# A change to a kernel

A Trainium2 kernel in raw Bass. Each change is traced through the code before it is run; then its result is given, and at the end why.

## The inputs

From the reference program:

~~~python
D_MODEL = 1024
BATCH = 1
SEQ = 512
DEPTH = 1
DEC_BATCH = 1
DEC_SEQ = 32
PAST_LEN = 1024
CHUNK = 64
N_META = 16
CONV_CH = 512
CONV_WIDTH = 31
SB_HEADS = 8
SB_HEAD_DIM = 64
SB_WIDTH = SB_HEADS * SB_HEAD_DIM
MIX_WIDTH = CONV_CH + SB_WIDTH
IN_WIDTH = 2 * CONV_CH + 3 * SB_WIDTH
Q_BLOCK = 128
N_GROUPS = 4
EXPERTS_PER_GROUP = 8
N_EXPERTS = N_GROUPS * EXPERTS_PER_GROUP
TOP_K = 2
D_EXPERT = 256
EPS = 1e-6
kernel_name = 'hymba_conformer_stickbreak_hmoe_stream'
_drawn_inputs = setup_inputs
def setup_inputs(seed: int = 0) -> dict:
    key = jax.random.key(seed)
    ks = jax.random.split(key, 24)
    f32 = jnp.float32
    nrm = lambda k, shape, s: jax.random.normal(k, shape, f32) * s
    return {
        'x_prompt': nrm(ks[0], (BATCH, SEQ, D_MODEL), 1.0),
        'x_sample': nrm(ks[1], (DEC_BATCH, DEC_SEQ, D_MODEL), 1.0),
        'cache_k': nrm(ks[2], (DEPTH, DEC_BATCH, PAST_LEN, SB_HEADS, SB_HEAD_DIM), 1.0),
        'cache_v': nrm(ks[3], (DEPTH, DEC_BATCH, PAST_LEN, SB_HEADS, SB_HEAD_DIM), 1.0),
        'cache_conv': nrm(ks[4], (DEPTH, DEC_BATCH, CONV_WIDTH - 1, CONV_CH), 0.5),
        'meta_tokens': nrm(ks[5], (N_META, D_MODEL), 1.0),
        'g_mix': 1.0 + nrm(ks[6], (DEPTH, D_MODEL), 0.02),
        'w_in': nrm(ks[7], (DEPTH, D_MODEL, IN_WIDTH), D_MODEL ** -0.5),
        'conv_w': nrm(ks[8], (DEPTH, CONV_WIDTH, CONV_CH), CONV_WIDTH ** -0.5),
        'conv_b': nrm(ks[9], (DEPTH, CONV_CH), 0.02),
        'conv_ln_g': 1.0 + nrm(ks[10], (DEPTH, CONV_CH), 0.02),
        'conv_ln_b': nrm(ks[11], (DEPTH, CONV_CH), 0.02),
        'g_sb': 1.0 + nrm(ks[12], (DEPTH, SB_WIDTH), 0.02),
        'w_out': nrm(ks[13], (DEPTH, MIX_WIDTH, D_MODEL), MIX_WIDTH ** -0.5),
        'g_ffn': 1.0 + nrm(ks[14], (DEPTH, D_MODEL), 0.02),
        'w_router_group': nrm(ks[15], (DEPTH, D_MODEL, N_GROUPS), D_MODEL ** -0.5),
        'b_router_group': nrm(ks[16], (DEPTH, N_GROUPS), 0.01),
        'w_router_expert': nrm(ks[17], (DEPTH, D_MODEL, N_EXPERTS), D_MODEL ** -0.5),
        'b_router_expert': nrm(ks[18], (DEPTH, N_EXPERTS), 0.01),
        'w_expert_in': nrm(ks[19], (DEPTH, N_EXPERTS, D_MODEL, 2 * D_EXPERT), D_MODEL ** -0.5),
        'w_expert_out': nrm(ks[20], (DEPTH, N_EXPERTS, D_EXPERT, D_MODEL), D_EXPERT ** -0.5),
        'g_final': 1.0 + nrm(ks[21], (D_MODEL,), 0.02),
    }
def setup_inputs(seed=0):
    import zlib
    import numpy as np
    out = dict(_drawn_inputs(seed))
    spreads = {}
    factors = {'conv_ln_b': 3.663,
     'g_ffn': 2.726,
     'b_router_group': 8.0,
     'b_router_expert': 4.091,
     'g_final': 2.749}
    for name, (base, spread) in spreads.items():
        noise = np.random.default_rng([zlib.crc32(name.encode()), seed]).standard_normal(out[name].shape)
        drawn = base * np.exp(spread * noise) if base else spread * noise
        out[name] = __import__('jax').numpy.asarray(drawn.astype(out[name].dtype))
    for name, factor in factors.items():
        out[name] = (out[name] * factor).astype(out[name].dtype)
    return out
~~~

## The kernel

This version passes the check below. Parts that the changes do not touch are left out, as marked.

~~~python
from contextlib import ExitStack
import concourse.bass as bass
from concourse import mybir
ALU = mybir.AluOpType
ACT = mybir.ActivationFunctionType
AX = mybir.AxisListType
F32 = mybir.dt.float32
BF16 = mybir.dt.bfloat16
I32 = mybir.dt.int32
U32 = mybir.dt.uint32
P = 128
D = 1024
KD = D // P
CC = 512
NI = CC // P
HEADS, HD = 8, 64
META, SEQ, TS, PAST = 16, 512, 32, 1024
TP = META + SEQ
S0 = TP + 16
COLS = S0 + TS
HALF = COLS // 2
ROWS = [P, P, P, P, COLS - 4 * P]
NC = len(ROWS)
TAPS = 31
HIST = TAPS - 1
UW = HIST + TP + HIST + TS
US = HIST + TP
EPS = 1e-6
NEG = -1.0e30
ZCLAMP = 30.0
NG, EPG, NE, FE = 4, 8, 32, 256
TILE = 64
NTILE = COLS // TILE
BIGF = 65536.0
PAIRS = NE // 2
RING = 3
LN_VAR, LN_ROOT = 4, 7
WSLOTS = 6
def build(nc, x_prompt, x_sample, cache_k, cache_v, cache_conv, meta, g_mix, w_in, conv_w, conv_b,
          ln_g, ln_b, g_sb, w_out, g_ffn, w_rg, b_rg, w_re, b_re, w_ei, w_eo, g_fin,
          y_p, y_s, nk_p, nv_p, ncv_p, nk_s, nv_s, ncv_s):
    with ExitStack() as ctx:
        def sb(name, shape, dt=F32):
            return ctx.enter_context(nc.sbuf_tensor(name, shape, dt))
        def sem(name):
            return ctx.enter_context(nc.semaphore(name))
        ps = ctx.enter_context(nc.psum_tensor("ps", [P, 8, 512], F32))
# ... lines 48 to 58 left out
        ident = sb("ident", [P, P])
# ... lines 60 to 68 left out
        stat_o = sb("stat_o", [P, NC * HEADS])
        nhalf = sb("nhalf", [P, 1])
        valid = sb("valid", [P, NC])
        mixt = ht
        qt = qk[:, 0:NI, :]
        kt = qk[:, NI:2 * NI, :]
        h2t = qk
# ... lines 76 to 78 left out
        def part(lo, n):
            return big[:, lo:lo + n]
# ... lines 81 to 108 left out
        wi = [t[:, 0:4096].rearrange("p (k n) -> p k n", k=KD) for t in slots]
        wo = [t[:, 4096:6144].rearrange("p (k n) -> p k n", k=2) for t in slots]
        xg = [cw[:, 1024 * b:1024 * b + 1024] for b in range(3)]
        yg = [cw[:, 3072 + 1024 * b:4096 + 1024 * b] for b in range(3)]
        rest = lowf[:, 12288:14256]
        xt = [t.rearrange("p (k t) -> p k t", k=KD) for t in (cw[:, 6144:7168], cw[:, 7168:8192], rest[:, 0:1024])]
        sil = [rest[:, 1024 + 128 * b:1152 + 128 * b].rearrange("p (k t) -> p k t", k=2) for b in range(2)]
        act2 = [rest[:, 1280 + 128 * b:1408 + 128 * b].rearrange("p (k t) -> p k t", k=2) for b in range(2)]
        tab = rest[:, 1536:1536 + 4 * PAIRS].rearrange("p (g f) -> p g f", f=4)
        idx = [rest[:, 1600 + b:1601 + b].bitcast(I32) for b in range(3)]
        oidx = [rest[:, 1604 + b:1605 + b].bitcast(I32) for b in range(3)]
        gat = [rest[:, 1608 + b:1609 + b] for b in range(3)]
        fill = cw[:, 0:576]
        def rt(lo, n):
            return cw[:, 1024 + lo:1024 + lo + n]
        lg = rt(0, NC * 36).rearrange("p (c n) -> p c n", c=NC)
# ... lines 125 to 130 left out
        io32 = rt(1792, NE)
        io4 = rt(1824, NG)
        colid = rt(1832, NC)
        bias36 = rt(1840, 36)
        gex = rt(1880, NC * NG)
        og = rt(1904, NC * NG)
        ent = [rt(1936 + 20 * b, 20).rearrange("p (c f) -> p c f", f=4) for b in range(2)]
# ... lines 138 to 141 left out
        cnt = sb("cnt", [1, NE + 1], I32)
# ... lines 143 to 147 left out
        h2_dram = nc.dram_tensor("h2_dram", (COLS, D), F32, kind="Internal").ap()
        tab_dram = nc.dram_tensor("tab_dram", (COLS * NE, 4), F32, kind="Internal").ap()
        y_dram = nc.dram_tensor("y_dram", (2 * COLS, D), F32, kind="Internal").ap()
# ... lines 151 to 159 left out
        router_loaded = sem("router_loaded")
        wi_loaded = [sem(f"wi_loaded{q}") for q in range(2 * RING)]
# ... lines 162 to 210 left out
        res_done = sem("res_done")
# ... lines 212 to 224 left out
        ent_ready = sem("ent_ready")
# ... lines 226 to 230 left out
        pe_passed = sem("pe_passed")
        pool_passed = sem("pool_passed")
        idx_ready = sem("idx_ready")
        oidx_ready = sem("oidx_ready")
        gathered = [sem(f"gathered{b}") for b in range(3)]
        xg_turned = sem("xg_turned")
        xt_ready = sem("xt_ready")
        gu_done = sem("gu_done")
        sil_ready = sem("sil_ready")
        act_ready = sem("act_ready")
        y_done = sem("y_done")
        yg_ready = sem("yg_ready")
        scattered = [sem(f"scattered{b}") for b in range(3)]
        y_loaded = [sem(f"y_loaded{c}") for c in range(NC)]
        gfn_loaded = sem("gfn_loaded")
        sum_ready = sem("sum_ready")
        ssq3_ready = sem("ssq3_ready")
# ... lines 248 to 253 left out
        N_CONST = 18
# ... lines 255 to 266 left out
        NS = len(steps)
        sums = [sum(not st["last"] for st in steps[:s + 1]) for s in range(NS)]
        unit_bank = lambda unit: 6 + unit if unit < 2 else 4 + unit % 2
        block = ctx.enter_context(nc.Block())
        def pair_loop(eng, step, tail=0):
            for g in range(RING):
                step(g, g, 0)
            rounds = (PAIRS - tail) // RING
            with eng.Fori(1, rounds) as n:
                for s in range(RING):
                    step(n * RING + s, s, n)
            for g in range(rounds * RING, PAIRS):
                step(g, g % RING, g // RING)
        def peeled(g):
            return isinstance(g, int)
        @block.sync
        def _(sp):
            xp = x_prompt[0]
            sp.dma_start(x[0:META, 0, :], meta).then_inc(x_loaded[0], 16)
# ... lines 286 to 336 left out
            sp.wait_ge(small_stored, 16 * 8)
            sp.dma_start(wrt[:, :, 0:NG], w_rg[0].rearrange("(k p) n -> p k n", p=P)).then_inc(router_loaded, 16)
            sp.dma_start(wrt[:, :, NG:], w_re[0].rearrange("(k p) n -> p k n", p=P)).then_inc(router_loaded, 16)
            sp.dma_start(gff, g_ffn[0:1].broadcast_to([P, D])).then_inc(router_loaded, 16)
            def load_pair(g, s, n):
                for half in range(2):
                    q = 2 * s + half
                    if not peeled(g) or g >= RING:
                        sp.wait_ge(y_done, g - RING + 1)
                    e = bass.ds(g * 2 + half, 1)
                    sp.dma_start(wi[q], w_ei[0, e].rearrange("a (k p) n -> p (a k) n", p=P)).then_inc(wi_loaded[q], 16)
                    sp.dma_start(wo[q], w_eo[0, e].rearrange("a (k p) n -> p (a k) n", p=P)).then_inc(wo_loaded[q], 16)
            for g in range(2):
                load_pair(g, g, 0)
            sp.wait_ge(res_done, NC)
            sp.dma_start(bias36[:, 0:NG], b_rg[0:1].broadcast_to([P, NG])).then_inc(router_loaded, 16)
            sp.dma_start(bias36[:, NG:], b_re[0:1].broadcast_to([P, NE])).then_inc(router_loaded, 16)
            for c in range(NC):
                sp.wait_ge(h2_ready, c + 1)
                sp.dma_start(h2_dram[P * c:P * c + ROWS[c], :], h2[c % 2][0:ROWS[c], :]).then_inc(h2_stored[c % 2], 16)
            sp.wait_ge(ent_ready, 1)
            sp.wait_ge(h2_stored[0], 16 * 3)
            sp.wait_ge(h2_stored[1], 16 * 2)
            load_pair(2, 2, 0)
            sp.wait_ge(tab_stored, 16 * 2 * NC)
            for half in range(2):
                sp.dma_start(tab[TILE * half:TILE * half + TILE], tab_dram[0:TILE * NE, :].rearrange(
                    "(s h g) f -> h s g f", h=2, g=PAIRS)[half]).then_inc(tab_loaded, 16)
            with sp.Fori(1, PAIRS // RING) as n:
                for s in range(RING):
                    load_pair(n * RING + s, s, n)
            for g in range(PAIRS // RING * RING, PAIRS):
                load_pair(g, g % RING, g // RING)
            sp.wait_ge(y_done, PAIRS)
            sp.dma_start(gfn, g_fin.rearrange("(a d) -> a d", a=1).broadcast_to([P, D])).then_inc(gfn_loaded, 16)
            for b in range(3):
                sp.wait_ge(scattered[b], 16 * len(range(b, PAIRS, 3)))
            for c in range(NC):
                for k, dst in enumerate((y0[c], y1[c])):
                    lo = k * COLS + P * c
                    if c < 4:
                        sp.dma_start(dst, y_dram[lo:lo + P, :]).then_inc(y_loaded[c], 16)
                    else:
                        sp.dma_start(dst[0:16, :], y_dram[lo:lo + 16, :]).then_inc(y_loaded[c], 16)
                        sp.dma_start(dst[32:64, :], y_dram[lo + 32:lo + 64, :]).then_inc(y_loaded[c], 16)
            for c in range(NC):
                sp.wait_ge(yo_ready, c + 1)
# ... lines 384 to 392 left out
        def _(pool):
            done = [0]
            def const(ins):
                done[0] += 1
                ins.then_inc(const_ready, 1)
            def settled():
                pool.wait_ge(const_ready, done[0])
# ... lines 400 to 412 left out
            def keep(t, op, mult, fill=0.0):
                const(pool.affine_select(out=t, in_=t, pattern=[[-mult, P]], compare_op=op, fill=fill,
                                         base=0, channel_multiplier=mult))
# ... lines 416 to 423 left out
            def root(t):
                roots[0] += 1
                pool.wait_ge(var_ready, roots[0])
                pool.tensor_tensor(t, t, nhalf[0:t.shape[0], :].broadcast_to(list(t.shape)), ALU.pow).then_inc(rstd_ready, 1)
# ... lines 428 to 459 left out
            for c in range(NC):
                root(stat[0:ROWS[c], 32 + c:33 + c])
            pool.wait_ge(res_done, NC)
            pool.memset(fill, BIGF).then_inc(zero_ready, 1)
            pool.iota(io32, [[1, NE]], base=0, channel_multiplier=0, allow_small_or_imprecise_dtypes=True).then_inc(zero_ready, 1)
            pool.iota(ecol, [[1, PAIRS], [PAIRS, 2]], base=0, channel_multiplier=0, allow_small_or_imprecise_dtypes=True).then_inc(zero_ready, 1)
            pool.iota(io4, [[1, NG]], base=0, channel_multiplier=0, allow_small_or_imprecise_dtypes=True).then_inc(zero_ready, 1)
            pool.iota(colid, [[P, NC]], base=0, channel_multiplier=1, allow_small_or_imprecise_dtypes=True).then_inc(zero_ready, 1)
            pool.memset(lg[:, 4, :], 0.0).then_inc(zero_ready, 1)
            pool.memset(ent[0], 0.0).then_inc(zero_ready, 1)
            pool.memset(ent[1], 0.0).then_inc(zero_ready, 1)
            pool.wait_ge(zero_ready, 1)
            pool.dma_start(tab_dram.rearrange("(p r) f -> p (r f)", p=P), fill).then_inc(tab_filled, 16)
            pool.wait_ge(tab_filled, 16)
            pool.wait_ge(ent_ready, 1)
            for k in range(2):
                for c in range(NC):
                    w = ROWS[c]
                    pool.indirect_dma_start(
                        out=tab_dram, out_offset=bass.IndirectOffsetOnAxis(ap=adr[k][0:w, c:c + 1].bitcast(U32), axis=0),
                        in_=ent[k][0:w, c, :], in_offset=None, bounds_check=COLS * NE - 1,
                        oob_is_err=False).then_inc(tab_stored, 16)
            pool.wait_ge(tab_loaded, 16 * 2)
            pool.wait_ge(h2_stored[0], 16 * 3)
            pool.wait_ge(h2_stored[1], 16 * 2)
            pool.memset(cw[:, 0:3072], 0.0).then_inc(pool_chain, 1)
            pool.wait_ge(pool_chain, 3)
            def gather(g, s, n):
                g1 = bass.ds(g, 1)
                if not peeled(g) or g >= RING:
                    pool.wait_ge(yg_ready, g - RING + 1)
                if not peeled(g) or g >= RING:
                    pool.wait_ge(xg_turned, g - RING + 1)
                pool.tensor_copy(idx[s], tab[:, g1, 0:1].rearrange("p a f -> p (a f)")).then_inc(idx_ready, 1)
                pool.tensor_copy(gat[s], tab[:, g1, 2:3].rearrange("p a f -> p (a f)")).then_inc(idx_ready, 1)
                pool.wait_ge(idx_ready, g * 2 + 2)
                pool.sem_inc(pool_passed, 1)
                pool.indirect_dma_start(
                    out=xg[s], out_offset=None, in_=h2_dram,
                    in_offset=bass.IndirectOffsetOnAxis(ap=idx[s].bitcast(U32), axis=0),
                    bounds_check=COLS - 1, oob_is_err=False).then_inc(gathered[s], 16)
            def scatter(g, s, n):
                if not peeled(g) or g >= RING:
                    pool.wait_ge(scattered[s], n * 16)
                pool.tensor_copy(oidx[s], tab[:, bass.ds(g, 1), 1:2].rearrange("p a f -> p (a f)")).then_inc(oidx_ready, 1)
                pool.wait_ge(oidx_ready, g + 1)
                pool.wait_ge(yg_ready, g + 1)
                pool.sem_inc(pool_passed, 1)
                pool.indirect_dma_start(
                    out=y_dram, out_offset=bass.IndirectOffsetOnAxis(ap=oidx[s].bitcast(U32), axis=0),
                    in_=yg[s], in_offset=None, bounds_check=2 * COLS - 1,
                    oob_is_err=False).then_inc(scattered[s], 16)
            def step(g, s, n):
                if not peeled(g) or g >= RING:
                    scatter(g - RING, s, n - 1)
                gather(g, s, n)
            pair_loop(pool, step)
            for g in range(PAIRS - RING, PAIRS):
                scatter(g, g % RING, g // RING)
            for c in range(NC):
                w = ROWS[c]
                pool.wait_ge(y_loaded[c], 32 if c < 4 else 64)
                pool.tensor_tensor(y0[c][0:w, :], y0[c][0:w, :], y1[c][0:w, :], ALU.add).then_inc(y01_ready, 1)
                if c >= 1:
# ... lines 524 to 526 left out
        def _(pe):
            pe.wait_ge(const_ready, N_CONST)
            pe.wait_ge(vec_loaded, 16 * 5)
            pe.transpose(ps[:, 4, 0:24], vecrow[0:24, :], ident[0:24, 0:24]).then_inc(small_turned, 1)
            def turn_input(c):
                w = ROWS[c]
                pe.wait_ge(h_ready, c + 1)
                if c >= 2:
                    pe.wait_ge(ht_ready, c - 1)
                pt = ps[:, 2 * (c % 2):2 * (c % 2) + 2, :].rearrange("p b (k t) -> p (b k) t", t=P)
                for k in range(KD):
                    mm = pe.transpose(pt[:, k, 0:w], h1[c % 2][0:w, P * k:P * k + P], ident[0:w, 0:w])
                mm.then_inc(h_turned, 1)
            def values(c):
                if c == 0:
                    pe.wait_ge(wv_loaded, 16)
                    pe.wait_ge(small_ready, 3)
                if c >= 2:
                    pe.wait_ge(v_ready, c - 1)
                w = ROWS[c]
                pe.wait_ge(ht_ready, c + 1)
                for k in range(KD):
                    mm = pe.matmul(ps[0:w, 4 + c % 2, :], ht[:, k, P * c:P * c + w], wv[:, k, :],
                                   start=k == 0, stop=k == KD - 1)
                mm.then_inc(v_done, 1)
# ... lines 552 to 669 left out
            def variance():
                pe.wait_ge(devsq_ready, NI)
                for half in range(2):
                    for i in range(NI):
                        mm = pe.matmul(ps[:, 4 + half, 0:HALF], nones[:, :],
                                       lnsq[:, i, HALF * half:HALF * half + HALF],
                                       start=i == 0, stop=i == NI - 1)
                mm.then_inc(var_done, 1)
# ... lines 678 to 714 left out
            def project(c):
                w = ROWS[c]
                if c >= 2:
                    pe.wait_ge(x2_ready, c - 1)
                for n in range(2):
                    for k in range(KD):
                        mm = pe.matmul(ps[0:w, 4 + 2 * (c % 2) + n, :], mixt[:, k, P * c:P * c + w],
                                       wout[:, k, 512 * n:512 * n + 512], start=k == 0, stop=k == KD - 1)
                mm.then_inc(res_done, 1)
            def turn_h2(c):
                w = ROWS[c]
                pe.wait_ge(h2_ready, c + 1)
                if c >= 1:
                    pe.wait_ge(h2t_ready, c)
                else:
                    pe.wait_ge(co_ready, 2)
                pt = ps[:, 0:2, :].rearrange("p b (k t) -> p (b k) t", t=P)
                for k in range(KD):
                    mm = pe.transpose(pt[:, k, 0:w], h2[c % 2][0:w, P * k:P * k + P], ident[0:w, 0:w])
                mm.then_inc(h2_turned, 1)
            def logits(c):
                if c == 0:
                    pe.wait_ge(router_loaded, 16 * 3)
                    pe.wait_ge(mixb_ready, NC)
                w = ROWS[c]
                pe.wait_ge(h2t_ready, c + 1)
                for k in range(KD):
                    mm = pe.matmul(ps[0:w, 2, 36 * c:36 * c + 36], h2t[:, k, P * c:P * c + w], wrt[:, k, :],
                                   start=k == 0, stop=k == KD - 1, skip_group_check=True)
                mm.then_inc(logit_done, 1)
# ... lines 745 to 764 left out
            def turn(g, s, n):
                pe.wait_ge(gathered[s], n * 16 + 16)
                if not peeled(g) or g >= 1:
                    pe.wait_ge(xt_ready, g)
                for k in range(KD):
                    mm = pe.transpose(ps[:, k // 4, P * (k % 4):P * (k % 4) + P], xg[s][:, P * k:P * k + P], ident[:, :])
                mm.then_inc(xg_turned, 1)
            def gate_up(g, s, n, half):
# ... lines 773 to 778 left out
                for m in range(4):
                    for k in range(KD):
                        mm = pe.matmul(ps[:, 2 + half, TILE * m:TILE * m + TILE], wi[q][:, k, P * m:P * m + P],
                                       xt[s][:, k, TILE * half:TILE * half + TILE],
                                       start=k == 0, stop=k == KD - 1, skip_group_check=True)
                mm.then_inc(gu_done, 1)
            def down(g, s, n):
                for half in range(2):
                    pe.wait_ge(wo_loaded[2 * s + half], n * 16 + 16)
                pe.wait_ge(act_ready, g * 2 + 2)
                if not peeled(g) or g >= 1:
                    pe.wait_ge(yg_ready, g)
                for m in range(2):
                    for k in range(2):
                        for half in range(2):
                            mm = pe.matmul(ps[TILE * half:TILE * half + TILE, 4 + m, :], act2[half][:, k, :],
                                           wo[2 * s + half][:, k, 512 * m:512 * m + 512], start=k == 0, stop=k == 1,
                                           skip_group_check=True)
                mm.then_inc(y_done, 1)
            def step(g, s, n):
                if not (peeled(g) and g == PAIRS - 1):
                    turn(g + 1, (s + 1) % RING, n if s + 1 < RING else n + 1)
                gate_up(g, s, n, 0)
                if not (peeled(g) and g == 0):
                    down(g - 1, (s - 1) % RING, n if s > 0 else n - 1)
                gate_up(g, s, n, 1)
            pe.wait_ge(ent_ready, 1)
            turn(0, 0, 0)
            pair_loop(pe, step, tail=1)
            down(PAIRS - 1, (PAIRS - 1) % RING, (PAIRS - 1) // RING)
        @block.scalar
        def _(act):
            def square_sum(out, src, acc):
                return act.activation(out, src, ACT.Square, accum_out=acc)
            def sumsq_input(c):
                w = ROWS[c]
                act.wait_ge(x_loaded[c], 32 if c in (0, 4) else 16)
                if c >= 1:
                    act.wait_ge(ssq_ready, c)
                square_sum(sq1[0:w, :], x[0:w, c, :], stat[0:w, c:c + 1]).then_inc(ssq_ready, 1)
            def copy_v(c):
                w = ROWS[c]
                act.wait_ge(v_done, c + 1)
                act.copy(v[0:w, c, :], ps[0:w, 4 + c % 2, :]).then_inc(v_ready, 1)
# ... lines 823 to 837 left out
            for i in range(NI):
                act.wait_ge(proj_done, 9 + 2 * i)
                act.activation(kt[:, i, :].rearrange("p (a t) -> p a t", a=2), ps[:, 0:2, 0:HALF], ACT.Copy).then_inc(qk_done, 1)
                act.wait_ge(proj_done, 10 + 2 * i)
                act.activation(qt[:, i, :].rearrange("p (a t) -> p a t", a=2), ps[:, 2:4, 0:HALF], ACT.Copy,
# ... lines 843 to 847 left out
            def weights(s):
                st = steps[s]
                (r0, r1), n = st["rows"], st["n"]
                act.wait_ge(zr_ready, s + 1)
                if s >= 3:
                    act.wait_ge(av_done, s - 2)
                act.activation(wt[s % 3][r0:r1, 0:n], ps[r0:r1, s % 4, 0:n], ACT.Exp).then_inc(w_ready, 1)
# ... lines 855 to 888 left out
            def copy_h2t(c):
                w = ROWS[c]
                act.wait_ge(h2_turned, c + 1)
                act.copy(h2t[:, :, P * c:P * c + w],
                         ps[:, 0:2, :].rearrange("p b (k t) -> p (b k) t", t=P)[:, :, 0:w]).then_inc(h2t_ready, 1)
# ... lines 894 to 907 left out
            def silu(g, half):
                act.wait_ge(gu_done, g * 2 + half + 1)
                if not peeled(g) or g >= 1:
                    act.wait_ge(act_ready, g * 2 + half - 1)
                act.activation(sil[half], ps[:, 2 + half, 0:2 * TILE].rearrange("p (k t) -> p k t", k=2),
                               ACT.Silu).then_inc(sil_ready, 1)
            def gated_rows(g, s, n):
                act.wait_ge(y_done, g + 1)
                if not peeled(g) or g >= RING:
                    act.wait_ge(scattered[s], n * 16)
                act.activation(yg[s].rearrange("p (m n) -> p m n", m=2), ps[:, 4:6, :],
                               ACT.Copy, scale=gat[s]).then_inc(yg_ready, 1)
            def step(g, s, n):
                silu(g, 0)
                if not (peeled(g) and g == 0):
                    gated_rows(g - 1, (s - 1) % RING, n if s > 0 else n - 1)
                silu(g, 1)
            pair_loop(act, step, tail=1)
            gated_rows(PAIRS - 1, (PAIRS - 1) % RING, (PAIRS - 1) // RING)
            for c in range(NC):
                w = ROWS[c]
                act.wait_ge(sum_ready, c + 1)
                if c >= 1:
# ... lines 931 to 933 left out
        def _(dve):
            chain = [0]
            rooted = [0]
            def halves(t):
                return t.rearrange("p (a t) -> p a t", a=2)
            def link(ins):
                chain[0] += 1
                ins.then_inc(dve_chain, 1)
                dve.wait_ge(dve_chain, chain[0])
            def rstd(dst, src, scale):
                dve.tensor_scalar(dst, src, scale, EPS, ALU.mult, ALU.add).then_inc(var_ready, 1)
                rooted[0] += 1
                dve.wait_ge(rstd_ready, rooted[0])
            def scale_input(c):
                w = ROWS[c]
                dve.wait_ge(ssq_ready, c + 1)
                rstd(stat[0:w, 24 + c:25 + c], stat[0:w, c:c + 1], 1.0 / D)
                if c >= 2:
                    dve.wait_ge(h_turned, c - 1)
                dve.tensor_scalar(h1[c % 2][0:w, :], x[0:w, c, :], stat[0:w, 24 + c:25 + c], None,
                                  ALU.mult).then_inc(h_ready, 1)
            def copy_ht(c):
                w = ROWS[c]
                dve.wait_ge(h_turned, c + 1)
                pt = ps[:, 2 * (c % 2):2 * (c % 2) + 2, :].rearrange("p b (k t) -> p (b k) t", t=P)
                dve.tensor_tensor(ht[:, :, P * c:P * c + w], pt[:, :, 0:w],
                                  vt[:, 0:KD].unsqueeze(2).broadcast_to([P, KD, w]), ALU.mult).then_inc(ht_ready, 1)
            scale_input(0)
            scale_input(1)
# ... lines 963 to 967 left out
            CW = UW - HIST
            def tap(i, j):
                if j == 0:
                    link(dve.tensor_scalar(conv[:, i, :], u[:, i, 0:CW], cwt[:, i, 0:1], None, ALU.mult))
                else:
                    link(dve.scalar_tensor_tensor(conv[:, i, :], u[:, i, j:j + CW], cwt[:, i, j:j + 1],
                                                  conv[:, i, :], ALU.mult, ALU.add))
                if j == TAPS - 1:
                    for dst, src in ((yc[:, i, 0:TP], conv[:, i, 0:TP]), (yc[:, i, S0:COLS], conv[:, i, US:US + TS])):
                        dve.tensor_scalar(dst, src, vt[:, 8 + i:9 + i], None, ALU.add).then_inc(yc_ready, 1)
# ... lines 978 to 989 left out
            def deviations():
                dve.wait_ge(mean_done, 1)
                dve.wait_ge(yc_ready, 2 * NI)
                for i in range(NI):
                    dve.scalar_tensor_tensor(halves(yc[:, i, :]), ps[:, 4:6, 0:HALF], 1.0 / CC,
                                             halves(yc[:, i, :]), ALU.mult, ALU.add).then_inc(dev_ready, 1)
            def variances():
                dve.wait_ge(var_done, 1)
                dve.tensor_scalar(halves(lnv), ps[:, 4:6, 0:HALF], -1.0 / CC, EPS, ALU.mult, ALU.add).then_inc(lnv_ready, 1)
            def layer_norm():
                dve.wait_ge(lnr_done, 1)
                dve.wait_ge(lnv_ready, 1)
                link(dve.tensor_tensor(lnt, lnr, lnr, ALU.mult))
                link(dve.tensor_tensor(lnt, lnt, lnv, ALU.mult))
                link(dve.tensor_scalar(lnt, lnt, -0.5, 1.5, ALU.mult, ALU.add))
                link(dve.tensor_tensor(lnr, lnr, lnt, ALU.mult))
                dve.wait_ge(dev_ready, NI)
                for i in range(NI):
                    dve.tensor_tensor(yc[:, i, :], yc[:, i, :], lnr, ALU.mult).then_inc(norm_ready, 1)
            def clamp(s):
                st = steps[s]
                (r0, r1), n = st["rows"], st["n"]
                dve.wait_ge(z_ready, s + 1)
                if s >= 3:
                    dve.wait_ge(el_ready, s - 2)
                dve.tensor_scalar(za[s % 3][r0:r1, 0:n], ps[r0:r1, s % 4, 0:n], ZCLAMP, None, ALU.min).then_inc(zc_ready, 1)
            def softplus(s):
                st = steps[s]
                (r0, r1), n = st["rows"], st["n"]
                dve.wait_ge(l_done, s + 1)
                if s >= 3:
                    dve.wait_ge(zr_ready, s - 2)
                    dve.wait_ge(cs_ready, sums[s - 3])
                dve.tensor_tensor(el[s % 3][r0:r1, 0:n], ps[r0:r1, s % 4, 0:n], za[s % 3][r0:r1, 0:n],
                                  ALU.max).then_inc(el_ready, 1)
# ... lines 1025 to 1065 left out
            for c in range(NC):
                w = ROWS[c]
                dve.wait_ge(o_turned, c + 1)
                dve.tensor_tensor(mixt[:, NI:2 * NI, P * c:P * c + w],
                                  ps[:, 2 + c % 2, :].rearrange("p (i t) -> p i t", i=NI)[:, :, 0:w],
                                  vt[:, 20:24].unsqueeze(2).broadcast_to([P, NI, w]), ALU.mult).then_inc(mixb_ready, 1)
            dve.wait_ge(router_loaded, 16 * 3)
            for c in range(NC):
                w = ROWS[c]
                dve.wait_ge(res_done, c + 1)
                dve.tensor_tensor(x[0:w, c, :].rearrange("p (a n) -> p a n", a=2), x[0:w, c, :].rearrange("p (a n) -> p a n", a=2),
                                  ps[0:w, 4 + 2 * (c % 2):6 + 2 * (c % 2), :], ALU.add).then_inc(x2_ready, 1)
# ... lines 1078 to 1084 left out
            def v5(k):
                return sm[:, 5 * k:5 * k + 5]
            def wide(t, n):
                return t.unsqueeze(2).broadcast_to([P, NC, n])
            def over(t, n):
                return t.unsqueeze(1).broadcast_to([P, NC, n])
            def c3(t):
                return t.rearrange("p (c n) -> p c n", c=NC)
            gmax, gsum, m1, m2, esum, e2, first, t0, t1, pg, p1, p2 = (v5(k) for k in range(12))
            dve.wait_ge(router_loaded, 16 * 5)
            dve.wait_ge(zero_ready, 8)
            dve.wait_ge(logit_done, NC)
# ... lines 1097 to 1101 left out
            link(dve.tensor_reduce(gmax, lgg, AX.X, ALU.max))
            dve.tensor_tensor(c3(gex), lgg, wide(gmax, NG), ALU.subtract).then_inc(gsub_ready, 1)
            def first_of(dst, src, top, iota, n, scratch):
                link(dve.tensor_tensor(c3(scratch), src, wide(top, n), ALU.is_equal))
                link(dve.scalar_tensor_tensor(c3(scratch), c3(scratch), -1000.0, over(iota, n), ALU.mult, ALU.add))
                link(dve.tensor_reduce(first, c3(scratch), AX.X, ALU.min))
                link(dve.tensor_tensor(c3(dst), c3(scratch), wide(first, n), ALU.is_equal))
# ... lines 1109 to 1152 left out
            link(dve.tensor_copy(cnt[:, 0:NE], ps[0:1, 3, NE * NC:NE * NC + NE]))
            dve.tensor_copy(cnt[:, NE:NE + 1], sm[0:1, 100:101]).then_inc(ent_ready, 1)
            def copy_xt(g, s):
                dve.wait_ge(xg_turned, g + 1)
                if not peeled(g) or g >= RING:
                    dve.wait_ge(gu_done, (g - RING) * 2 + 2)
                dve.tensor_copy(xt[s], ps[:, 0:2, :].rearrange("p b (k t) -> p (b k) t", t=P)).then_inc(xt_ready, 1)
            def gate_times_up(g, half):
                dve.wait_ge(sil_ready, g * 2 + half + 1)
                if not peeled(g) or g >= 1:
                    dve.wait_ge(y_done, g)
                dve.tensor_tensor(act2[half], sil[half], ps[:, 2 + half, 2 * TILE:4 * TILE].rearrange("p (k t) -> p k t", k=2),
                                  ALU.mult).then_inc(act_ready, 1)
            def step(g, s, n):
                if not (peeled(g) and g == PAIRS - 1):
                    copy_xt(g + 1, (s + 1) % RING)
                for half in range(2):
                    gate_times_up(g, half)
            dve.wait_ge(tab_loaded, 32)
            copy_xt(0, 0)
            pair_loop(dve, step, tail=1)
            def add_experts(c):
                w = ROWS[c]
                dve.wait_ge(y01_ready, c + 1)
                dve.tensor_tensor(x[0:w, c, :], x[0:w, c, :], y0[c][0:w, :], ALU.add).then_inc(sum_ready, 1)
            def norm_out(c):
                w = ROWS[c]
                dve.wait_ge(ssq3_ready, c + 1)
                rstd(stat[0:w, 40 + c:41 + c], stat[0:w, 16 + c:17 + c], 1.0 / D)
                dve.scalar_tensor_tensor(yo[c][0:w, :], x[0:w, c, :], stat[0:w, 40 + c:41 + c], gfn[0:w, :],
                                         ALU.mult, ALU.mult).then_inc(yo_ready, 1)
# ... lines 1184 to 1189 left out
_INS = ['x_prompt', 'x_sample', 'cache_k', 'cache_v', 'cache_conv', 'meta_tokens', 'g_mix', 'w_in',
        'conv_w', 'conv_b', 'conv_ln_g', 'conv_ln_b', 'g_sb', 'w_out', 'g_ffn', 'w_router_group',
        'b_router_group', 'w_router_expert', 'b_router_expert', 'w_expert_in', 'w_expert_out', 'g_final']
_OUTS = [(1, SEQ, D), (1, TS, D), (1, 1, TP, HEADS, HD), (1, 1, TP, HEADS, HD), (1, 1, HIST, CC),
         (1, 1, TS, HEADS, HD), (1, 1, TS, HEADS, HD), (1, 1, HIST, CC)]
def kernel(**inputs):
# ... lines 1196 to 1201 left out
    for name in _INS:
        a = _np.ascontiguousarray(inputs[name])
        arrays[f"in_{name}"] = a
        args.append(nc.dram_tensor(f"in_{name}", a.shape, _mybir.dt.from_np(a.dtype), kind="ExternalInput").ap())
    for i, shape in enumerate(_OUTS):
        args.append(nc.dram_tensor(f"out_{i}", shape, _mybir.dt.float32, kind="ExternalOutput").ap())
# ... lines 1208 to 1211 left out
~~~

## The check

Each version is built for the chip and then run in the instruction-level simulator with its race detector on. The run must end, and the outputs must be finite and agree with the reference within bounds. A version can fail by a data race, a semaphore race, a deadlock, NaN or inf, wrong values, a read of memory that it has not written, or a refusal by the build. The simulator fills memory that was never written with NaN and refuses most reads of bytes that still belong to an earlier tile. The race detector takes semaphore waits and drains, with what follows from them, as order. Queue order serves between TensorE's matmuls and transposes, except in the row-tile case below; on another engine it does not order a compute instruction's write after an earlier compute instruction's read, whatever the distance. It also counts as data races, when nothing orders them, two engines on one PSUM bank and 32-partition quadrant, reads included; two matmuls from different row tiles of one tiling mode into one bank and quadrant; and two Pool instructions in which different Q7 cores both read or both write the same 16 partitions, the cores being counted from each operand's start partition. A wait on an engine's compute instruction covers its earlier compute instructions. Most reads of SBUF or PSUM bytes last written under another tensor's name are refused, padding included.

## Change 1, to the kernel above

~~~diff
--- before.py
+++ after.py
@@ -35,6 +35,7 @@
 PAIRS = NE // 2
 RING = 3
 LN_VAR, LN_ROOT = 4, 7
+LAG = 5
 WSLOTS = 6
 def build(nc, x_prompt, x_sample, cache_k, cache_v, cache_conv, meta, g_mix, w_in, conv_w, conv_b,
           ln_g, ln_b, g_sb, w_out, g_ffn, w_rg, b_rg, w_re, b_re, w_ei, w_eo, g_fin,
@@ -69,6 +70,7 @@
         stat_o = sb("stat_o", [P, NC * HEADS])
         nhalf = sb("nhalf", [P, 1])
         valid = sb("valid", [P, NC])
+        bias36 = sb("bias36", [P, NG + NE])
         mixt = ht
         qt = qk[:, 0:NI, :]
         kt = qk[:, NI:2 * NI, :]
@@ -118,6 +120,7 @@
         idx = [rest[:, 1600 + b:1601 + b].bitcast(I32) for b in range(3)]
         oidx = [rest[:, 1604 + b:1605 + b].bitcast(I32) for b in range(3)]
         gat = [rest[:, 1608 + b:1609 + b] for b in range(3)]
+        more_tab = rest[0:TILE, 1612:1616]
         fill = cw[:, 0:576]
         def rt(lo, n):
             return cw[:, 1024 + lo:1024 + lo + n]
@@ -131,7 +134,6 @@
         io32 = rt(1792, NE)
         io4 = rt(1824, NG)
         colid = rt(1832, NC)
-        bias36 = rt(1840, 36)
         gex = rt(1880, NC * NG)
         og = rt(1904, NC * NG)
         ent = [rt(1936 + 20 * b, 20).rearrange("p (c f) -> p c f", f=4) for b in range(2)]
@@ -231,6 +233,7 @@
         pe_passed = sem("pe_passed")
         pool_passed = sem("pool_passed")
         idx_ready = sem("idx_ready")
+        gat_ready = sem("gat_ready")
         oidx_ready = sem("oidx_ready")
         gathered = [sem(f"gathered{b}") for b in range(3)]
         xg_turned = sem("xg_turned")
@@ -241,6 +244,19 @@
         y_done = sem("y_done")
         yg_ready = sem("yg_ready")
         scattered = [sem(f"scattered{b}") for b in range(3)]
+        more_free = sem("more_free")
+        more_loaded = sem("more_loaded")
+        more_idx = sem("more_idx")
+        more_gathered = sem("more_gathered")
+        more_turned = sem("more_turned")
+        more_xt = sem("more_xt")
+        more_gu = sem("more_gu")
+        more_sil = sem("more_sil")
+        more_act = sem("more_act")
+        more_rows = sem("more_rows")
+        more_scaled = sem("more_scaled")
+        more_scattered = sem("more_scattered")
+        experts_done = sem("experts_done")
         y_loaded = [sem(f"y_loaded{c}") for c in range(NC)]
         gfn_loaded = sem("gfn_loaded")
         sum_ready = sem("sum_ready")
@@ -279,6 +295,19 @@
                 step(g, g % RING, g // RING)
         def peeled(g):
             return isinstance(g, int)
+        def each_further_tile(eng, tile):
+            eng.wait_ge(ent_ready, 1)
+            most = eng.value_load(cnt[0:1, NE:NE + 1], min_val=0, max_val=COLS)
+            with eng.If(most > TILE):
+                n = eng.alloc_register("tiles")
+                eng.reg_mov(n, 0)
+                with eng.Fori(0, NE) as e:
+                    tokens = eng.value_load(cnt[0:1, bass.ds(e, 1)], min_val=0, max_val=COLS)
+                    with eng.If(tokens > TILE):
+                        tiles = eng.snap((tokens + (TILE - 1)) // TILE, min_val=2, max_val=NTILE)
+                        with eng.Fori(1, tiles) as t:
+                            tile(eng.snap(n, min_val=0, max_val=2 * NTILE), e, t)
+                            eng.reg_add(n, n, 1)
         @block.sync
         def _(sp):
             xp = x_prompt[0]
@@ -338,39 +367,64 @@
             sp.dma_start(wrt[:, :, 0:NG], w_rg[0].rearrange("(k p) n -> p k n", p=P)).then_inc(router_loaded, 16)
             sp.dma_start(wrt[:, :, NG:], w_re[0].rearrange("(k p) n -> p k n", p=P)).then_inc(router_loaded, 16)
             sp.dma_start(gff, g_ffn[0:1].broadcast_to([P, D])).then_inc(router_loaded, 16)
-            def load_pair(g, s, n):
+            sp.dma_start(bias36[:, 0:NG], b_rg[0:1].broadcast_to([P, NG])).then_inc(router_loaded, 16)
+            sp.dma_start(bias36[:, NG:], b_re[0:1].broadcast_to([P, NE])).then_inc(router_loaded, 16)
+            def load_wi(g, s, half):
+                q = 2 * s + half
+                if not peeled(g) or g >= RING:
+                    sp.wait_ge(gu_done, (g - RING) * 2 + half + 1)
+                e = bass.ds(g * 2 + half, 1)
+                sp.dma_start(wi[q], w_ei[0, e].rearrange("a (k p) n -> p (a k) n", p=P)).then_inc(wi_loaded[q], 16)
+            def load_wo(g, s):
+                if not peeled(g) or g >= RING:
+                    sp.wait_ge(y_done, g - RING + 1)
                 for half in range(2):
                     q = 2 * s + half
-                    if not peeled(g) or g >= RING:
-                        sp.wait_ge(y_done, g - RING + 1)
                     e = bass.ds(g * 2 + half, 1)
-                    sp.dma_start(wi[q], w_ei[0, e].rearrange("a (k p) n -> p (a k) n", p=P)).then_inc(wi_loaded[q], 16)
                     sp.dma_start(wo[q], w_eo[0, e].rearrange("a (k p) n -> p (a k) n", p=P)).then_inc(wo_loaded[q], 16)
-            for g in range(2):
-                load_pair(g, g, 0)
-            sp.wait_ge(res_done, NC)
-            sp.dma_start(bias36[:, 0:NG], b_rg[0:1].broadcast_to([P, NG])).then_inc(router_loaded, 16)
-            sp.dma_start(bias36[:, NG:], b_re[0:1].broadcast_to([P, NE])).then_inc(router_loaded, 16)
+            load_wi(0, 0, 0)
+            load_wi(0, 0, 1)
             for c in range(NC):
                 sp.wait_ge(h2_ready, c + 1)
                 sp.dma_start(h2_dram[P * c:P * c + ROWS[c], :], h2[c % 2][0:ROWS[c], :]).then_inc(h2_stored[c % 2], 16)
+                if c == 0:
+                    load_wo(0, 0)
+                elif c < 3:
+                    load_wi(1, 1, c - 1)
+                elif c == 3:
+                    load_wo(1, 1)
             sp.wait_ge(ent_ready, 1)
             sp.wait_ge(h2_stored[0], 16 * 3)
             sp.wait_ge(h2_stored[1], 16 * 2)
-            load_pair(2, 2, 0)
             sp.wait_ge(tab_stored, 16 * 2 * NC)
             for half in range(2):
                 sp.dma_start(tab[TILE * half:TILE * half + TILE], tab_dram[0:TILE * NE, :].rearrange(
                     "(s h g) f -> h s g f", h=2, g=PAIRS)[half]).then_inc(tab_loaded, 16)
-            with sp.Fori(1, PAIRS // RING) as n:
+            sp.wait_ge(gathered[1], 16)
+            load_wi(2, 2, 0)
+            load_wi(2, 2, 1)
+            def step(g, s):
+                load_wi(g, s, 0)
+                load_wo(g - 1, (s - 1) % RING)
+                load_wi(g, s, 1)
+            for g in range(RING, 2 * RING):
+                step(g, g % RING)
+            with sp.Fori(2, PAIRS // RING) as n:
                 for s in range(RING):
-                    load_pair(n * RING + s, s, n)
+                    step(n * RING + s, s)
             for g in range(PAIRS // RING * RING, PAIRS):
-                load_pair(g, g % RING, g // RING)
-            sp.wait_ge(y_done, PAIRS)
+                step(g, g % RING)
+            load_wo(PAIRS - 1, (PAIRS - 1) % RING)
+            def more(n, e, t):
+                sp.wait_ge(more_free, n + 1)
+                sp.dma_start(more_tab, tab_dram[bass.ds(t * (TILE * NE), TILE * NE), :].rearrange(
+                    "(s m) f -> s m f", m=NE)[:, bass.ds((e % 2) * PAIRS + e // 2, 1), :].rearrange(
+                    "s m f -> s (m f)")).then_inc(more_loaded, 16)
+                sp.dma_start(wi[0], w_ei[0, bass.ds(e, 1)].rearrange("a (k p) n -> p (a k) n", p=P)).then_inc(more_loaded, 16)
+                sp.dma_start(wo[0], w_eo[0, bass.ds(e, 1)].rearrange("a (k p) n -> p (a k) n", p=P)).then_inc(more_loaded, 16)
+            each_further_tile(sp, more)
+            sp.wait_ge(experts_done, 1)
             sp.dma_start(gfn, g_fin.rearrange("(a d) -> a d", a=1).broadcast_to([P, D])).then_inc(gfn_loaded, 16)
-            for b in range(3):
-                sp.wait_ge(scattered[b], 16 * len(range(b, PAIRS, 3)))
             for c in range(NC):
                 for k, dst in enumerate((y0[c], y1[c])):
                     lo = k * COLS + P * c
@@ -484,20 +538,20 @@
             pool.wait_ge(h2_stored[1], 16 * 2)
             pool.memset(cw[:, 0:3072], 0.0).then_inc(pool_chain, 1)
             pool.wait_ge(pool_chain, 3)
-            def gather(g, s, n):
-                g1 = bass.ds(g, 1)
-                if not peeled(g) or g >= RING:
-                    pool.wait_ge(yg_ready, g - RING + 1)
+            def gather(g, s):
                 if not peeled(g) or g >= RING:
                     pool.wait_ge(xg_turned, g - RING + 1)
-                pool.tensor_copy(idx[s], tab[:, g1, 0:1].rearrange("p a f -> p (a f)")).then_inc(idx_ready, 1)
-                pool.tensor_copy(gat[s], tab[:, g1, 2:3].rearrange("p a f -> p (a f)")).then_inc(idx_ready, 1)
-                pool.wait_ge(idx_ready, g * 2 + 2)
+                pool.tensor_copy(idx[s], tab[:, bass.ds(g, 1), 0:1].rearrange("p a f -> p (a f)")).then_inc(idx_ready, 1)
+                pool.wait_ge(idx_ready, g + 1)
                 pool.sem_inc(pool_passed, 1)
                 pool.indirect_dma_start(
                     out=xg[s], out_offset=None, in_=h2_dram,
                     in_offset=bass.IndirectOffsetOnAxis(ap=idx[s].bitcast(U32), axis=0),
                     bounds_check=COLS - 1, oob_is_err=False).then_inc(gathered[s], 16)
+            def gates(g, s):
+                if not peeled(g) or g >= RING:
+                    pool.wait_ge(yg_ready, g - RING + 1)
+                pool.tensor_copy(gat[s], tab[:, bass.ds(g, 1), 2:3].rearrange("p a f -> p (a f)")).then_inc(gat_ready, 1)
             def scatter(g, s, n):
                 if not peeled(g) or g >= RING:
                     pool.wait_ge(scattered[s], n * 16)
@@ -510,12 +564,49 @@
                     in_=yg[s], in_offset=None, bounds_check=2 * COLS - 1,
                     oob_is_err=False).then_inc(scattered[s], 16)
             def step(g, s, n):
-                if not peeled(g) or g >= RING:
-                    scatter(g - RING, s, n - 1)
-                gather(g, s, n)
-            pair_loop(pool, step)
-            for g in range(PAIRS - RING, PAIRS):
+                gather(g, s)
+                gates(g - LAG + RING, (s - LAG) % RING)
+                scatter(g - LAG, (s - LAG) % RING, n - 2 if s < LAG - RING else n - 1)
+            for g in range(RING):
+                gather(g, g)
+                gates(g, g)
+            for g in range(RING, LAG):
+                gather(g, g % RING)
+            for g in range(LAG, 3 * RING):
+                step(g, g % RING, g // RING)
+            with pool.Fori(3, PAIRS // RING) as n:
+                for s in range(RING):
+                    step(n * RING + s, s, n)
+            for g in range(PAIRS // RING * RING, PAIRS):
+                step(g, g % RING, g // RING)
+            for g in range(PAIRS - LAG, PAIRS):
+                if g + RING < PAIRS:
+                    gates(g + RING, g % RING)
                 scatter(g, g % RING, g // RING)
+            for b in range(3):
+                pool.wait_ge(scattered[b], 16 * len(range(b, PAIRS, 3)))
+            def more(n, e, t):
+                pool.wait_ge(more_loaded, n * 48 + 48)
+                pool.sem_inc(pool_passed, 1)
+                pool.tensor_copy(idx[0][0:TILE], more_tab[:, 0:1]).then_inc(more_idx, 1)
+                pool.tensor_copy(oidx[0][0:TILE], more_tab[:, 1:2]).then_inc(more_idx, 1)
+                pool.wait_ge(more_idx, n * 2 + 2)
+                pool.sem_inc(pool_passed, 1)
+                pool.indirect_dma_start(
+                    out=xg[0][0:TILE], out_offset=None, in_=h2_dram,
+                    in_offset=bass.IndirectOffsetOnAxis(ap=idx[0][0:TILE].bitcast(U32), axis=0),
+                    bounds_check=COLS - 1, oob_is_err=False).then_inc(more_gathered, 16)
+                pool.wait_ge(more_scaled, n + 1)
+                pool.sem_inc(pool_passed, 1)
+                pool.indirect_dma_start(
+                    out=y_dram, out_offset=bass.IndirectOffsetOnAxis(ap=oidx[0][0:TILE].bitcast(U32), axis=0),
+                    in_=yg[0][0:TILE], in_offset=None, bounds_check=2 * COLS - 1,
+                    oob_is_err=False).then_inc(more_scattered, 16)
+                pool.wait_ge(more_scattered, n * 16 + 16)
+                pool.sem_inc(more_free, 1)
+            pool.sem_inc(more_free, 1)
+            each_further_tile(pool, more)
+            pool.sem_inc(experts_done, 1)
             for c in range(NC):
                 w = ROWS[c]
                 pool.wait_ge(y_loaded[c], 32 if c < 4 else 64)
@@ -734,7 +825,7 @@
                 mm.then_inc(h2_turned, 1)
             def logits(c):
                 if c == 0:
-                    pe.wait_ge(router_loaded, 16 * 3)
+                    pe.wait_ge(router_loaded, 16 * 5)
                     pe.wait_ge(mixb_ready, NC)
                 w = ROWS[c]
                 pe.wait_ge(h2t_ready, c + 1)
@@ -806,6 +897,28 @@
             turn(0, 0, 0)
             pair_loop(pe, step, tail=1)
             down(PAIRS - 1, (PAIRS - 1) % RING, (PAIRS - 1) // RING)
+            def more(n, e, t):
+                pe.wait_ge(more_gathered, n * 16 + 16)
+                pe.sem_inc(pe_passed, 1)
+                for k in range(KD):
+                    mm = pe.transpose(ps[:, k // 4, P * (k % 4):P * (k % 4) + TILE], xg[0][0:TILE, P * k:P * k + P],
+                                      ident[0:TILE, 0:TILE])
+                mm.then_inc(more_turned, 1)
+                pe.wait_ge(more_xt, n + 1)
+                pe.sem_inc(pe_passed, 1)
+                for m in range(4):
+                    for k in range(KD):
+                        mm = pe.matmul(ps[:, 2, TILE * m:TILE * m + TILE], wi[0][:, k, P * m:P * m + P],
+                                       xt[0][:, k, 0:TILE], start=k == 0, stop=k == KD - 1, skip_group_check=True)
+                mm.then_inc(more_gu, 1)
+                pe.wait_ge(more_act, n + 1)
+                pe.sem_inc(pe_passed, 1)
+                for m in range(2):
+                    for k in range(2):
+                        mm = pe.matmul(ps[0:TILE, 4 + m, :], act2[0][:, k, :], wo[0][:, k, 512 * m:512 * m + 512],
+                                       start=k == 0, stop=k == 1)
+                mm.then_inc(more_rows, 1)
+            each_further_tile(pe, more)
         @block.scalar
         def _(act):
             def square_sum(out, src, acc):
@@ -913,6 +1026,7 @@
                                ACT.Silu).then_inc(sil_ready, 1)
             def gated_rows(g, s, n):
                 act.wait_ge(y_done, g + 1)
+                act.wait_ge(gat_ready, g + 1)
                 if not peeled(g) or g >= RING:
                     act.wait_ge(scattered[s], n * 16)
                 act.activation(yg[s].rearrange("p (m n) -> p m n", m=2), ps[:, 4:6, :],
@@ -924,6 +1038,13 @@
                 silu(g, 1)
             pair_loop(act, step, tail=1)
             gated_rows(PAIRS - 1, (PAIRS - 1) % RING, (PAIRS - 1) // RING)
+            def more(n, e, t):
+                act.wait_ge(more_gu, n + 1)
+                act.activation(sil[0], ps[:, 2, 0:2 * TILE].rearrange("p (k t) -> p k t", k=2), ACT.Silu).then_inc(more_sil, 1)
+                act.wait_ge(more_rows, n + 1)
+                act.activation(yg[0][0:TILE].rearrange("p (m n) -> p m n", m=2), ps[0:TILE, 4:6, :], ACT.Copy,
+                               scale=more_tab[:, 2:3]).then_inc(more_scaled, 1)
+            each_further_tile(act, more)
             for c in range(NC):
                 w = ROWS[c]
                 act.wait_ge(sum_ready, c + 1)
@@ -1069,7 +1190,7 @@
                 dve.tensor_tensor(mixt[:, NI:2 * NI, P * c:P * c + w],
                                   ps[:, 2 + c % 2, :].rearrange("p (i t) -> p i t", i=NI)[:, :, 0:w],
                                   vt[:, 20:24].unsqueeze(2).broadcast_to([P, NI, w]), ALU.mult).then_inc(mixb_ready, 1)
-            dve.wait_ge(router_loaded, 16 * 3)
+            dve.wait_ge(router_loaded, 16 * 5)
             for c in range(NC):
                 w = ROWS[c]
                 dve.wait_ge(res_done, c + 1)
@@ -1171,6 +1292,13 @@
             dve.wait_ge(tab_loaded, 32)
             copy_xt(0, 0)
             pair_loop(dve, step, tail=1)
+            def more(n, e, t):
+                dve.wait_ge(more_turned, n + 1)
+                dve.tensor_copy(xt[0][:, :, 0:TILE], ps[:, 0:2, :].rearrange("p b (k t) -> p (b k) t", t=P)[:, :, 0:TILE]).then_inc(more_xt, 1)
+                dve.wait_ge(more_sil, n + 1)
+                dve.tensor_tensor(act2[0], sil[0], ps[:, 2, 2 * TILE:4 * TILE].rearrange("p (k t) -> p k t", k=2),
+                                  ALU.mult).then_inc(more_act, 1)
+            each_further_tile(dve, more)
             def add_experts(c):
                 w = ROWS[c]
                 dve.wait_ge(y01_ready, c + 1)
~~~

### Trace

1. Hunks in order.
- `LAG = 5` is added.
- `bias36` becomes its own [P, 36] tensor, 144 bytes per partition, and leaves `cw`. `more_tab = rest[0:TILE, 1612:1616]` is new.
- `gat_ready`, twelve `more_*` semaphores and `experts_done` are new (14 in all), as is `each_further_tile`.
- Sync: bias loads move earlier, `load_pair` splits into `load_wi` and `load_wo`, a `gathered[1]` wait and `more` arrive, and the end waits on `experts_done`.
- Pool: `gather`, `gates` and `scatter` are separated, with scatter lagging by 5. `more` is added.
- PE, Activation and Vector get `more`. `router_loaded` waits become 80. `gated_rows` waits on `gat_ready`.

2. Space. The tensors behind `slots`, `big` and `lowf` are declared in left-out lines, so the total cannot be formed. Growth is 144 bytes. `rest` is 14256-12288 = 1968 wide, so columns 1612 to 1615 exist and miss `idx` (1600-1602), `oidx` (1604-1606) and `gat` (1608-1610). `tab` ends at 1600.

3. `bias36` and `router_loaded`. Three loads plus two bias loads give 80. Can a 48 wait be met by mixed increments? The printed waits in `logits` and before `x2_ready` are now both 80, the full total, so no subset satisfies them. The bias DMAs follow the `small_stored` wait, which sync already passed for the three loads before them, so there is no cycle. They no longer need `res_done`, because the destination is no longer in `cw`. The add that reads `bias36` is left out, but it comes after a Vector wait of 80.

4. Removed `sp.wait_ge(res_done, NC)`. The following stores wait on `h2_ready`. Pair 0 and pair 1 loads previously ran before that wait, so their slots were already free then. They now happen at the same point or later. Nothing could have reused them in between, since they held live weights in the old order too.

5. First weights. Program order is `wi` 0, `wo` 0 after `h2_ready` 1, `wi` 1 halves after 2 and 3, `wo` 1 after 4, then `wi` 2 after `gathered[1]` reaches 16. Does the last wait close a cycle? `gather(1)` needs `tab_loaded` 32, issued before the wait, and no weights. Could `gather(4)` meet the wait of 16? It waits `xg_turned` 2, and `turn(1)` waits `gathered[1]` 16, so gather 1 has always finished first.

6. Weight ring. g=3 waits `gu_done` 1 for `wi[0]`, then loads `wo` 2 with no slot wait. That is its first use, after `ent_ready` and both `h2_stored` waits, as before. It then waits `gu_done` 2 for `wi[1]`. For g=9: `gu_done` 13 is gate_up(6,0), `wo` 8 waits `y_done` 6 = down(5), and `wi[1]` waits `gu_done` 14. Each is exactly the last reader of the overwritten buffer. For g=15, slot 0: `gu_done` 25, then `wo` 14 in slot 2 waits `y_done` 12, then 26; finally `wo` 15 waits `y_done` 13. PE order per step is gate_up(g,0), down(g-1), gate_up(g,1), which matches the load order. The loop `Fori(2, 5)` covers g=6..14. The `wi_loaded` wait in `gate_up` is partly left out; `wo_loaded` is waited at n*16+16, and the next load into that slot waits for that down.

7. Pool gathers. g=0..2 gather and copy gates; 3 and 4 gather only, on `xg_turned` 1 and 2. `turn(1)` sits in PE step 0, so both are reachable. Overwriting `idx[s]` and `xg[s]` for g needs `turn(g-3)`, which waited the whole gather g-3; hence the removed `yg_ready` wait was needed only for `gat`. `idx_ready` now has one increment per gather, and `g + 1` agrees.

8. Pool lagged part. g=5 (s=2, n=1): gates(3, 0), scatter(0, 0, 0). g=6: gates(4, 1), scatter(1, 1, 0). g=8 (n=2): scatter(3, 0, 1). In the loop at n=3: g=9 gives scatter(4, 1, 1), g=10 scatter(5, 2, 1), g=11 scatter(6, 0, 2), all equal to g//3 and g%3. g=15: gates(13, 1), scatter(10, 1, 3). The tail does gates(14, 2) with scatter(11), gates(15, 0) with scatter(12), then 13, 14, 15. All 16 gates and scatters occur once.

9. Deadlock across the lag? At step g Pool waits `yg_ready` g-4, that is gated_rows(g-5). It needs gates(g-5), issued three steps earlier; scatter(g-8), likewise; and down(g-5), which PE reaches after turn(g-3), whose gather is already issued. For g=5 this is gathers 0..2. No cycle appears.

10. `gat` handover. gates(g) waits `yg_ready` g-2, so gated_rows(g-3) has finished reading. `act.wait_ge(gat_ready, g + 1)` orders the new read. `yg[s]` is rewritten after `scattered[s]` n*16, while scatter g itself waits `yg_ready` g+1, so only one scatter per semaphore is outstanding and the 16-count waits are exact. Pool copies all start at partition 0, so the same Q7 core keeps the same partitions.

11. End of experts. Sync drops its `y_done` 16 and `scattered` waits. Pool waits all three `scattered` totals (96, 80, 80) before `pool.sem_inc(experts_done, 1)`. The waits block the sequencer before the increment. Scatter 15 followed `yg_ready` 16, hence `y_done` 16 and every reader of weights and gates. The `gfn`, `y0` and `y1` loads are therefore covered.

12. `each_further_tile`. `cnt` is written by two copies, the first linked, the last incrementing `ent_ready`, and every engine waits on that before `value_load`. The earlier version computed only 64 positions per expert and matched the reference, so an overflowing expert is unlikely in these inputs; the body should be skipped, though it must build and be sound.

13. Body. n counts equally on all engines. Table column `(e % 2) * PAIRS + e // 2` matches the `ecol` iota [[1,PAIRS],[PAIRS,2]]. t reaches 8, and 9*2048 = 18432 = COLS*NE, in bounds. `more_loaded` is 48 per tile, all awaited. Chain: gathered, turned, xt, gu, sil, act, rows, scaled, scattered, then `more_free`; each buffer's reuse waits behind that. Activation reads `more_tab` after `more_rows`, which follows `more_loaded` through Pool. Matmuls write PSUM only, half a bank of bank 2 and 512 columns of banks 4 and 5; Pool touches no PSUM.

14. Semaphores. The 14 new names are set against the 256 on the core, of which some are reserved. The printed lists are short, and the left-out declarations leave the total unformed. The Trainium skill does not say how many registers the nested loops may use.

15. Weighing. No printed line gives a certain fault. The riskiest new access is the early gather with late gate copy: `xg_turned` closes the gather, and the `yg_ready`/`gat_ready` pair closes `gat`. Remaining risk is the unseen space total and building of the nested dynamic loops. The forecast is a pass.

Verdict before the run: it passes the check (chance of passing: 80 in 100).

### Result

The version passed the check.

## Why change 1 passed

A near version failed with a semaphore race:

~~~text
SemaphoreRace: DVE (I-4621) waits for semaphore $118 router_loaded >= 48, which can be met by SP (I-129) (incremented it to 16), SP (I-130) (incremented it to 32), SP (I-131) (incremented it to 48) and also by SP (I-131) (incremented it to 48), SP (I-132) (incremented it to 64), SP (I-133) (incremented it to 80): on hardware the wait may pass after either.
~~~

From that version to this one:

~~~diff
--- before.py
+++ after.py
@@ -826,5 +826,5 @@
             def logits(c):
                 if c == 0:
-                    pe.wait_ge(router_loaded, 16 * 3)
+                    pe.wait_ge(router_loaded, 16 * 5)
                     pe.wait_ge(mixb_ready, NC)
                 w = ROWS[c]
@@ -1191,5 +1191,5 @@
                                   ps[:, 2 + c % 2, :].rearrange("p (i t) -> p i t", i=NI)[:, :, 0:w],
                                   vt[:, 20:24].unsqueeze(2).broadcast_to([P, NI, w]), ALU.mult).then_inc(mixb_ready, 1)
-            dve.wait_ge(router_loaded, 16 * 3)
+            dve.wait_ge(router_loaded, 16 * 5)
             for c in range(NC):
                 w = ROWS[c]
~~~

The place most easily broken is `router_loaded`. Five DMAs raise it by 16 each: two router weights, `gff` and, now directly behind them, the two `bias36` loads. A DMA's 16 is posted in parts by engines that finish independently, so with all five in flight a count of 48 does not show that the first three have landed.

The near version kept `dve.wait_ge(router_loaded, 16 * 3)`. Its message says that this wait for 48 can be met by I-129 to I-131 and also by increments of I-131 to I-133. This version waits for `16 * 5` on Vector and in `logits`. The five loads give exactly 80, so no partial mix can reach it.

Before the change, `sp.wait_ge(res_done, NC)` kept the bias loads back. `project(c)` waits for `x2_ready` from c = 2, and Vector raises that only behind its wait for 48, so that wait had passed before either bias load was issued. Moving the loads removed this order.

The longer wait closes no cycle: the loads follow `small_stored`, which `sync` has already awaited, and `bias36` no longer lies in `cw`. The rule comes from the message; the Trainium skill's DMA page gives the same arithmetic. The message names only the Vector wait; for `logits`, a wait of 48 alone was not run.

On a chip. No chip run of this version is shown, and a pass in the simulator leaves that open.

The trace in hindsight. The forecast was right. Step 3 decided it: it counted the five loads to 80, asked whether a 48 wait could be met by mixed increments, and closed that with the full total, the very fault of the near version. Step 4 covers the removed `res_done` wait only for the weight slots, without its role in holding back the bias increments. The final weighing puts the `xg` and `gat` handover first, though the near failure lay at `router_loaded`. Steps 2 and 14 rest on left-out declarations, step 6 partly on `gate_up`, and step 12 on a guess about expert sizes. The pass settles the space, the build of the nested loops and their registers; it does not show that a `more` body ran.

To carry over. When DMA loads that share a semaphore are moved earlier, check every wait on it for less than the total of all loads that may then be in flight, and find which removed wait had kept the later increments back.
